# A change to a kernel

A Trainium2 kernel in raw Bass. Each change is traced through the code before it is run; then its result is given, and at the end why.

## The inputs

From the reference program:

~~~python
D_MODEL = 1024
BATCH = 1
SEQ = 512
DEPTH = 1
EPS = 1e-6
NEG_INF = -1e30
FORCE_SCORE = 1e4
N_BRANCH = 3
GMLP_WIDTH = 1024
GMLP_GROUPS = 4
GMLP_GROUP_DIM = GMLP_WIDTH // GMLP_GROUPS
GMLP_CHUNK = 128
NSA_HEADS = 16
NSA_KV_GROUPS = 4
NSA_HEAD_DIM = 64
NSA_HPG = NSA_HEADS // NSA_KV_GROUPS
NSA_Q_WIDTH = NSA_HEADS * NSA_HEAD_DIM
NSA_KV_WIDTH = NSA_KV_GROUPS * NSA_HEAD_DIM
CMP_BLOCK = 32
CMP_STRIDE = 16
CMP_HIDDEN = 256
SEL_BLOCK = 64
SEL_TOP_N = 16
WINDOW = 512
NSA_Q_CHUNK = 64
RNN_WIDTH = 1024
RNN_HEADS = 16
RNN_HEAD_DIM = RNN_WIDTH // RNN_HEADS
CONV_WIDTH = 4
LRU_C = 8.0
D_FF = -(-8 * D_MODEL // (3 * 256)) * 256
IN_SPLITS = (GMLP_WIDTH, GMLP_WIDTH, NSA_Q_WIDTH, 6 * NSA_KV_WIDTH, N_BRANCH * NSA_HEADS, RNN_WIDTH, RNN_WIDTH, N_BRANCH * D_MODEL)
D_IN = sum(IN_SPLITS)
DEPTH_2 = 2
HEAD_DIM = 64
N_HEADS_A = 8
N_HEADS_B = 8
N_KV_HEADS_B = 2
DILATED_BRANCHES = ((128, 1), (512, 4), (2048, 16))
WINDOW_B = 128
REL_BUCKETS = 32
RWKV_HEAD = 64
def setup_inputs(seed=0):
    out = dict(first_inputs(seed))
    for name, value in second_inputs(seed + 1).items():
        if name != "x":
            out[name + "_2"] = value
    return out
def setup_inputs(seed=0):
    import zlib
    import numpy as np
    out = dict(_drawn_inputs(seed))
    spreads = {}
    factors = {'gmlp_ln_b': 2.707,
     'nsa_pe_k': 8.0,
     'rnn_ba': 4.947,
     'rnn_bx': 3.595,
     'attn_sink_2': 8.0,
     'rk_gn_w_2': 2.744,
     'rk_gn_b_2': 6.57,
     'rk_w1_2': 6.127,
     'rk_w2_2': 5.954}
    for name, (base, spread) in spreads.items():
        noise = np.random.default_rng([zlib.crc32(name.encode()), seed]).standard_normal(out[name].shape)
        drawn = base * np.exp(spread * noise) if base else spread * noise
        out[name] = __import__('jax').numpy.asarray(drawn.astype(out[name].dtype))
    for name, factor in factors.items():
        out[name] = (out[name] * factor).astype(out[name].dtype)
    return out
~~~

## The kernel

This version passes the check below. Parts that the changes do not touch are left out, as marked.

~~~python
import math
import numpy as np
import concourse.bass as bass
from concourse import mybir
F32 = mybir.dt.float32
F32R = mybir.dt.float32r
BF16 = mybir.dt.bfloat16
ALU = mybir.AluOpType
ACT = mybir.ActivationFunctionType
AX = mybir.AxisListType
P = 128
S = 512
D = 1024
NB = D // P
QT = S // P
PIECE = 2048
UNIT = 1024
RING = 3
# ... lines 19 to 22 left out
NFF = DFF // P
HFF = NFF // 2
# ... lines 25 to 29 left out
CH = 64
# ... lines 31 to 40 left out
RAW = ("wk1", "wv1")
# ... lines 42 to 53 left out
PIECES, PIECE0, SPLIT, SPLIT0 = [], {}, [], {}
for _name, _total in STREAM:
    PIECE0[_name] = len(PIECES)
    if _name not in RAW:
        SPLIT0[_name] = len(SPLIT)
    for _a in range(0, _total, PIECE):
        if _name not in RAW:
            SPLIT += [(_name, len(PIECES), _b) for _b in range(0, min(PIECE, _total - _a), UNIT)]
        PIECES.append((_name, _a, min(PIECE, _total - _a)))
GROUP_OF = {n: i for i, names in enumerate(GROUPS) for n in names}
GROUP_END = [max(s for s, (n, _, _) in enumerate(SPLIT) if n in names) + 1 for names in GROUPS]
SEAMS = (("w_o", "w_fi0"), ("w_fo1", "w_a2"), ("w_ao", "w_m100"))
ENTRY = {}
for _, _name in SEAMS:
    ENTRY.update({SPLIT0[_name] - 1 + _j: _j for _j in range(3)})
ENTRY[SPLIT0["w_m110"]] = 1
# ... lines 70 to 80 stand in the diff
NVEC = sum(n for _, n in VECS)
class Signals:
    def __init__(self, nc):
        self.nc, self.sems, self.counts, self.values = nc, {}, {}, {}
# ... lines 85 to 91 left out
    def at(self, *event):
        if self.counting:
            return self.values.get(event)
        return self.values[event]
class Lane:
    def __init__(self, name, e, signals):
        self.name, self.e, self.signals, self.met, self.newest = name, e, signals, {}, None
    def wait_ge(self, mark):
        if mark is None or self.signals.counting:
            return
        sem, value = mark
        if self.met.get(sem.name, 0) < value:
            self.met[sem.name] = value
            self.e.wait_ge(sem, value)
    def up(self, name, *events, by=1):
        s = self.signals
        s.counts[name] = s.counts.get(name, 0) + by
        self.newest = (s.semaphore(name), s.counts[name])
        for event in events:
            s.values[event] = self.newest
        return self.newest[0], by
# ... lines 113 to 122 left out
def memory(nc, I, out):
    g = Core()
    g.I, g.out, g.sig = I, out, Signals(nc)
    g.at = g.sig.at
    base = -(-nc.sbuf_base // 64) * 64
    g.psum = [nc.alloc_psum_tensor(f"bank{i}", [P, 512], F32) for i in range(4)]
    g.psum_pair = nc.alloc_psum_tensor("banks4_5", [P, 1024], F32)[:, :]
    g.psum += [g.psum_pair[:, 0:512], g.psum_pair[:, 512:1024]]
    g.psum += [nc.alloc_psum_tensor(f"bank{i}", [P, 512], F32) for i in range(6, 8)]
    g.bank_of, g.bank_last, g.turn, g.rotating = {}, {}, 0, ROT
    def area(name, at, n, dtype=F32):
        assert at + n <= (nc.sbuf_usable_end - base) // 4, (name, at, n)
        return nc.alloc_sbuf_tensor_at(name, [P, n], dtype, offset=base + 4 * at)[:, :]
    def pair(name, at, n):
        return [area(f"{name}_hi", at, n, F32R), area(f"{name}_lo", at + n, n, F32R)]
    def three(ap, b):
        return ap.rearrange("p (a b) -> p a b", b=b)
# ... lines 140 to 143 left out
        t.name, t.weights, t.last, t.kt, t.nx, t.next = name, weights, weights[-1], kt, next_norm, next_weights
# ... lines 145 to 147 left out
    class Shelf:
        def __init__(self, name, at, size):
            self.ap, self.top, self.size = area(name, at, size), 0, size
        def take(self, n):
            a = self.ap[:, self.top:self.top + n]
            self.top += n
            assert self.top <= self.size, (self.top, self.size)
            return a
        def take3(self, a, b):
            return three(self.take(a * b), b)
# ... lines 158 to 161 left out
    W0 = SLOT0 + 6 * UNIT
    END = 53200
    g.ring = area("ring", RING0, RING * PIECE)
    g.slots = [g.ring[:, i * PIECE:(i + 1) * PIECE] for i in range(RING)]
    k = Shelf("consts", CONST0, n_const)
    g.vec_t = k.take(NVEC)
    g.vec, at = {}, 0
# ... lines 169 to 176 left out
    g.split = pair("weights", SLOT0, 3 * UNIT)
# ... lines 178 to 180 left out
    L.hs = pair("h", W0, NB * S)
# ... lines 182 to 238 left out
    high = [area(f"y_hi{j}", at, NB * S, F32R) for j, at in enumerate((W1 + 2 * NB * S, W1))]
    low = [area(f"y_lo{j}", at, NB * S, F32R) for j, at in enumerate([W0 + c * NB * S for c in (2, 3, 4)] + [W1 + NB * S])]
    L.ys = [[high[c % 2], low[c]] for c in range(4)]
    L.mg = L.ii
    a = Shelf("merge", gate_at, 3 * S)
    L.gt, L.tt = [a.take(S) for _ in range(2)], a.take(S)
    F = Core()
    g.F = F
    F.hs = pair("ffn_h", W0, NB * S)
    F.prs = pair("ffn_p", W0 + 2 * NB * S, HFF * S)
# ... lines 249 to 254 stand in the diff
    W2 = W0 + 2 * NB * S
    a = Shelf("attn", W2, 2 * NB * S + 6 * S + QT * S + QT * P + 16)
    A.qT, A.kT, A.kb = a.take3(NB, S), a.take3(4, S), a.take3(2, S)
    A.VA, A.VB = a.take3(QT, S), a.take3(QT, P)
    outs = W2 + a.top
# ... lines 260 to 262 left out
    a = Shelf("attn_late", W0, 2 * NB * S)
    late = [a.take3(QT, S) for _ in range(4)]
    a = Shelf("attn_heads", W2B, 2 * QT * S + (ATT_SLOTS - 12) * S + 3 * 2 * 8 * QT)
# ... lines 266 to 282 left out
        at = W0 + layer * 2 * NB * S
        M.hs = pair(f"mlp{layer}_h", at, NB * S)
# ... lines 285 to 301 left out
    R.raw = [a.take(S) for _ in range(3)]
# ... lines 303 to 322 left out
    R.sg, R.ta, R.kd = (a.take3(2, S) for _ in range(3))
# ... lines 324 to 346 left out
    R.ys = pair("rwkv_y", W0, NB * S)
    heads_at = W3 + 2 * NB * S
    R.apart = {"ro_unit0": pair("ro_unit0", heads_at + 1208 + S, UNIT), "ro_unit2": pair("ro_unit2", W3 + 4 * UNIT, UNIT),
               "ro_unit3": pair("ro_unit3", W3, UNIT)}
    R.sqs = [R.sq, R.KB[:, 1, :]]
    late_rates = area("last_gate", W0 + 3 * NB * S, 2 * S)
    R.gates = {NB - 2: R.kd, NB - 1: three(late_rates, S)}
    a = Shelf("rwkv_out", heads_at, 2 * D + QT * D)
# ... lines 355 to 360 stand in the diff
    M.t = outcome("mlp0_out", ("w_m200", "w_m201"), HMLP, "rwkv", "w_rr", M.out, M.gains, None, M.relu, R.hT)
    R.t = outcome("rwkv_out", ("w_ro",), NB, "mlp1", "w_m110", rwkv_out, rwkv_gains, g.M[1].hs, stage="rwkv_out")
    M = g.M[1]
    M.t = outcome("mlp1_out", ("w_m210", "w_m211"), HMLP, None, None, M.out, M.gains, None, M.relu)
    return g
def cols(parts, k):
    return [p[:, k * S:(k + 1) * S] for p in parts]
def bank(g, pe, key, i=None):
    if i is None:
        i = g.turn % g.rotating
        g.turn += 1
    if i in g.bank_last:
        pe.wait_ge(g.at("drained", g.bank_last[i]))
    g.bank_last[i] = key
    g.bank_of[key] = i
    return g.psum[i]
def filled(g, lane, key):
    lane.wait_ge(g.at("filled", key))
    return g.psum[g.bank_of[key]]
# ... lines 380 to 384 left out
def raw_unit(g, s):
    name, piece, off = SPLIT[s]
    return piece, g.slots[piece % RING][:, off:off + UNIT]
def halves(g, s):
    if s in ENTRY:
        return g.entry[ENTRY[s]]
    if s - SPLIT0["w_ro"] in APART:
        return g.R.apart[APART[s - SPLIT0["w_ro"]]]
    j = s % 3
    return [q[:, j * UNIT:(j + 1) * UNIT] for q in g.split]
# ... lines 395 to 403 stand in the diff
    act.wait_ge(g.at("landed", piece))
# ... lines 405 to 412 stand in the diff
    hi, lo = halves(g, s)
    lane.wait_ge(g.at("high", s))
    lane.e.tensor_tensor(lo, raw, hi.bitcast(F32), ALU.subtract).then_inc(*lane.up(f"{lane.name}_unit_low", ("low", s)))
# ... lines 416 to 418 left out
def gemm_steps(name, kt, blocks):
    last = GROUP_END[GROUP_OF[name]]
    for nb in blocks:
        late = []
        for n in range(nb * kt, (nb + 1) * kt):
            if n % 8 == 7 and SPLIT0[name] + n // 8 + 3 < last:
                if n < (nb + 1) * kt - 1:
                    yield "unit", SPLIT0[name] + n // 8 + 3
                else:
                    late = [("unit", SPLIT0[name] + n // 8 + 3)]
        yield "block", nb
        yield from late
def token_steps(name, sets):
    last = GROUP_END[GROUP_OF[name]]
# ... lines 433 to 440 left out
def pe_gemm(g, pe, name, kt, blocks, part, ready, reads=False, after=None):
    for nb in blocks:
        key = (name, nb)
        ps = bank(g, pe, key)
        for k in range(kt):
            n = nb * kt + k
            s = SPLIT0[name] + n // 8
            hi, lo = (q[:, (n % 8) * P:(n % 8 + 1) * P] for q in halves(g, s))
            xh, xl = part(nb, k)
            pe.wait_ge(g.at("high", s))
            pe.wait_ge(g.at("low", s))
            for event in ready(nb, k):
                pe.wait_ge(g.at(*event))
            pe.e.matmul(ps[:, :], hi, xh, start=k == 0, stop=False, skip_group_check=True)
            pe.e.matmul(ps[:, :], hi, xl, start=False, stop=False, skip_group_check=True)
            m = pe.e.matmul(ps[:, :], lo, xh, start=False, stop=k == kt - 1, skip_group_check=True)
            if k == kt - 1:
                m.then_inc(*pe.up("pe_block", ("filled", key)))
            elif n % 8 == 7 or (reads and nb == blocks[-1]):
                m.then_inc(*pe.up("pe_part"))
            if n % 8 == 7:
                pe.mark("unit_read", s)
            if reads and nb == blocks[-1]:
                pe.mark("read", name, k)
        if after:
            after(nb)
def pe_token_gemm(g, pe, name, sets, part, ready, begun=0):
    for n in range(sets):
# ... lines 469 to 472 left out
        for k in range(0 if n else begun, NB):
            s = SPLIT0[name] + (n * NB + k) // 2
            hi, lo = (q[:, (k % 2) * 512:(k % 2) * 512 + 512] for q in halves(g, s))
            pe.wait_ge(g.at("high", s))
            pe.wait_ge(g.at("low", s))
            for qt, ps in enumerate(banks):
                for event in ready(k, qt):
                    pe.wait_ge(g.at(*event))
                xh, xl = (p[:, qt * P:(qt + 1) * P] for p in part(k))
# ... lines 482 to 504 left out
def seam_steps(name, kt):
    last = SPLIT0[name] + kt - 1
# ... lines 507 to 518 left out
def pe_out_product(g, pe, ps, name, kt, n, k, q, part, ready, last):
    f = n * kt + k
    s = SPLIT0[name] + f // 2
    hi, lo = (w[:, half_of(f % 2)] for w in halves(g, s))
    xh, xl = (x[:, q * P:(q + 1) * P] for x in part(k))
    pe.wait_ge(g.at("high", s))
    pe.wait_ge(g.at("low", s))
    for event in ready(k):
# ... lines 527 to 551 left out
def pe_half_block(g, pe, t, nb, half):
    key, s, at = (t.next, nb), SPLIT0[t.next] + nb, 2 * P * half
    ps = g.psum[g.bank_of[key]] if half else bank(g, pe, key)
    pe.wait_ge(g.at("high", s))
    pe.wait_ge(g.at("low", s))
    for k in range(NB):
        hi, lo = (w[:, k * P:(k + 1) * P] for w in halves(g, s))
        xh, xl = (x[:, at:at + 2 * P] for x in cols(t.parts, k))
# ... lines 560 to 563 left out
        pe.e.matmul(out, hi, xh, start=k == 0, stop=False, skip_group_check=True)
        pe.e.matmul(out, hi, xl, start=False, stop=False, skip_group_check=True)
# ... lines 566 to 576 left out
    for nb in range(3):
        pe_half_block(g, pe, t, nb, 1)
def pe_out_gemm(g, pe, name, kt, part, ready, t=None):
    for n in range(2):
        banks = [bank(g, pe, (name, (n, q))) for q in range(QT)]
        late = LATE if t and n else 0
        for k, q in [(k, q) for k in range(kt - late) for q in range(QT)] + [(k, q) for q in range(QT) for k in range(kt - late, kt)]:
# ... lines 584 to 587 left out
            hi, lo = (w[:, half_of(f % 2)] for w in halves(g, s))
# ... lines 589 to 612 left out
        ps = bank(g, pe, ("turned", t.nx, q, c), banks[c])
# ... lines 614 to 626 left out
        src, dst = t.out[:, q, half_of(n)], t.junk[q % 2]
    else:
        src, dst = filled(g, act, (t.last, (n, q)))[:, :], t.out[:, q, half_of(n)]
    act.e.activation(dst, src, ACT.Square, accum_out=g.st[:, q, n:n + 1]).then_inc(*act.up("act_norm", ("squared", t.name, n, q)))
# ... lines 631 to 651 left out
        high_part(g, act, (t.nx, q, c), turned_block(g, act, t, q, c), [turned_part(t, p, q, c) for p in t.parts])
def dve_turned(g, dve, t, q, columns=(0, 1)):
    for c in columns:
        low_part(g, dve, (t.nx, q, c), turned_block(g, dve, t, q, c), [turned_part(t, p, q, c) for p in t.parts])
# ... lines 656 to 659 left out
    for what, i in steps:
# ... lines 661 to 676 left out
def act_out(g, act, t):
    for what, i in out_steps(t.last, t.kt, True):
# ... lines 679 to 682 left out
    units = list(first_units(t.next)) if t.next else []
# ... lines 684 to 700 left out
    ps = filled(g, dve, (t.last, (n, q)))
# ... lines 702 to 704 left out
def dve_out_gain(g, dve, t, n, q):
# ... lines 706 to 708 left out
    src = out if t.junk else filled(g, dve, (t.last, (n, q)))[:, :]
    events = () if t.junk else (("drained", (t.last, (n, q))),)
    dve.e.tensor_tensor(out, src, t.gain[:, half_of(n)], ALU.mult).then_inc(*dve.up("dve_drained", ("gained", t.name, n, q), *events))
# ... lines 712 to 715 left out
def dve_stream(g, dve, t, q):
# ... lines 717 to 722 left out
    dve.e.scalar_tensor_tensor(x, t.out[:, q, :], g.st[:, q, 4:5], x, ALU.mult, ALU.add).then_inc(
# ... lines 724 to 734 left out
    for what, i in steps:
# ... lines 736 to 754 left out
def dve_out(g, dve, t):
    for what, i in out_steps(t.last, t.kt, True):
# ... lines 757 to 764 left out
    units = list(first_units(t.next)) if t.next else []
# ... lines 766 to 783 left out
    for q in range(QT if t.junk else 0):
        out = t.out[:, q, half_of(0)]
        pool.wait_ge(g.at("squared", t.name, 0, q))
        pool.e.tensor_tensor(out, out, t.gain[:, half_of(0)], ALU.mult).then_inc(*pool.up("pool_gained", ("gained", t.name, 0, q)))
# ... lines 788 to 794 stand in the diff
def high_part(g, act, key, src, part):
    act.e.activation(part[0], src, ACT.Copy).then_inc(*act.up("act_part_high", ("part_high", key)))
def low_part(g, lane, key, src, part):
    lane.wait_ge(g.at("part_high", key))
    lane.e.tensor_tensor(part[1], src, part[0].bitcast(F32), ALU.subtract).then_inc(
        *lane.up(f"{lane.name}_part_low", ("part_low", key)))
def split_events(key):
    return ("part_high", key), ("part_low", key)
def drain_copy(g, lane, key, dst, src, *events, last=True):
    events = events + ((("drained", key),) if last else ())
    if lane.name == "act":
        return lane.e.activation(dst, src, ACT.Copy).then_inc(*lane.up("act_drained", *events))
    return lane.e.tensor_copy(dst, src).then_inc(*lane.up("dve_drained", *events))
def turns(nb):
    return "act" if nb % 2 else "dve"
def part_of(parts):
    return lambda nb, k: cols(parts, k)
def pe_first_products(g, pe, q):
    L, s = g.L1, SPLIT0["w_v"]
    ps = bank(g, pe, ("w_v", (0, q)))
    pe.wait_ge(g.at("high", s))
    pe.wait_ge(g.at("low", s))
    for part in ("part_high", "part_low"):
        pe.wait_ge(g.at(part, ("pre_mix", q, 0)))
    for k in range(2):
        hi, lo = (w[:, half_of(k)] for w in halves(g, s))
        xh, xl = (x[:, q * P:(q + 1) * P] for x in cols(L.hs, k))
# ... lines 822 to 825 left out
def pe_front(g, pe):
# ... lines 827 to 833 left out
    pe_token_gemm(g, pe, "w_v", 2, lambda k: cols(L.hs, k), lambda k, q: [(part, ("pre_mix", q, k // 4)) for part in ("part_high", "part_low")],
                  begun=2)
# ... lines 836 to 840 left out
        ps = bank(g, pe, ("mixed", fb))
# ... lines 842 to 847 left out
def act_front(g, act):
# ... lines 849 to 851 left out
    units = first_units("w_v")
# ... lines 853 to 865 left out
    for what, i in token_steps("w_v", 2):
# ... lines 867 to 873 left out
    for what, i in gemm_steps("w_u", NB, range(NB)):
# ... lines 875 to 888 left out
def dve_front(g, dve):
    L, st = g.L1, g.L1.st
    dve.wait_ge(g.at("first_gain"))
    units = first_units("w_v")
# ... lines 893 to 905 left out
    for what, i in token_steps("w_v", 2):
# ... lines 907 to 920 left out
    for what, i in gemm_steps("w_u", NB, range(NB)):
# ... lines 922 to 936 left out
        ps = filled(g, dve, ("mixed", fb))
# ... lines 938 to 944 left out
    L, I = g.L1, g.I
# ... lines 946 to 949 left out
    for dst, src in ((g.vec_t, I["vecs"][:, :]), (g.tri, I["tri"][:, :]), (g.bd, I["bd"][:, :])):
        pool.e.dma_start(dst, src).then_inc(*pool.up("consts_landed", ("consts",), by=16))
    for dst, src in ((L.lng, I["ln_g"][0, :].partition_broadcast(P)), (L.lnb, I["ln_b"][0, :].partition_broadcast(P)),
                     (L.wsT, I["wsT"].rearrange("p (a b) -> p a b", b=P)),
                     (L.bsB, I["bs"][0, :].partition_broadcast(P).rearrange("p (a b) -> p a b", b=P))):
# ... lines 955 to 959 left out
def pe_nsa_in(g, pe):
# ... lines 961 to 963 left out
    ps = bank(g, pe, "gates")
    for event in split_events("gate_w"):
        pe.wait_ge(g.at(*event))
    for k in range(NB):
        xh, xl = cols(L.hs, k)
# ... lines 969 to 974 left out
    ps = bank(g, pe, "gates_t")
# ... lines 976 to 981 left out
    what, half = nb // 2, nb % 2
# ... lines 983 to 985 left out
        src = ps[64 * gi:64 * gi + 64, :]
# ... lines 987 to 996 left out
    for what, i in gemm_steps("w_q", NB, range(NB)):
# ... lines 998 to 1002 left out
    for dst, src in ((L.maskb, g.tri), (L.identb, g.ident)):
# ... lines 1004 to 1006 left out
    for what, i in gemm_steps("w_kv", NB, range(8)):
# ... lines 1008 to 1012 left out
    ps = filled(g, act, "gates_t")
# ... lines 1014 to 1019 left out
    for what, i in gemm_steps("w_q", NB, range(NB)):
# ... lines 1021 to 1026 left out
    for what, i in gemm_steps("w_kv", NB, range(8)):
# ... lines 1028 to 1036 left out
    L, I = g.L1, g.I
# ... lines 1038 to 1044 left out
    for kind, (src, name) in enumerate(((L.kc2, "pe_k"), (L.vc2, "pe_v"))):
# ... lines 1046 to 1051 left out
    pairs = src.rearrange("p (n j e) -> p e j n", j=8, e=2)[:, 0]
# ... lines 1053 to 1071 left out
    ps = bank(g, pe, "kc")
# ... lines 1073 to 1077 left out
    for nb in range(NB):
# ... lines 1079 to 1083 left out
    ps = bank(g, pe, "vc")
# ... lines 1085 to 1092 left out
        ps = bank(g, pe, ("cmp", qt))
# ... lines 1094 to 1103 left out
        ps = filled(g, act, ("hid", c))
# ... lines 1105 to 1110 left out
    for what, i in token_steps("w_vt", 1):
# ... lines 1112 to 1117 left out
        key = ("w_vt", (0, qt))
# ... lines 1119 to 1124 left out
    ps = filled(g, dve, "kc")
# ... lines 1126 to 1134 left out
        ps = filled(g, dve, ("cmp", qt))
# ... lines 1136 to 1146 left out
    for what, i in token_steps("w_vt", 1):
# ... lines 1148 to 1153 left out
        key = ("w_vt", (0, qt))
# ... lines 1155 to 1176 left out
    at = 0
# ... lines 1178 to 1200 left out
    key = nsa_split(m)
# ... lines 1202 to 1204 left out
    key = nsa_split(m)
# ... lines 1206 to 1211 left out
        for event in split_events(("nsa_q", hh)) + split_events(("nsa_k", hh // 2, br)):
# ... lines 1213 to 1215 left out
    for qt, at in score_blocks(i):
        for ps in banks:
            end_of = at + (qt + 1) * P
            pe.e.matmul(ps[:, end_of - P:end_of], L.identb, L.maskb, start=at == 0, stop=False, skip_group_check=True)
    for qt, at in score_blocks(i):
# ... lines 1221 to 1228 left out
        for par, ps in enumerate(banks):
# ... lines 1230 to 1235 left out
        ps = bank(g, pe, ("pt", n, i, par))
        for kt, at in weight_blocks(i):
# ... lines 1238 to 1247 left out
    for kt, at in weight_blocks(i):
# ... lines 1249 to 1257 left out
        ps = bank(g, pe, ("cpt", hh, par))
# ... lines 1259 to 1295 left out
        ps = filled(g, act, ("score", n, i, par))
        act.wait_ge(g.at("maximum", n, par, SCORE_SETS[i][-1]))
        for qt, at in score_blocks(i):
# ... lines 1299 to 1305 left out
    key = ("pt", n, i, par)
# ... lines 1307 to 1310 left out
    key = ("cpt", hh, par)
# ... lines 1312 to 1336 left out
        ps = filled(g, dve, ("score", n, i, par))
        if n >= 3:
            dve.wait_ge(g.at("weights_read", n - 3))
        for qt, at in score_blocks(i):
# ... lines 1341 to 1397 left out
        ps = bank(g, pe, ("ri", nb, j))
# ... lines 1399 to 1416 left out
        at = j * NB + nb
# ... lines 1418 to 1437 left out
    for what, i in gemm_steps("w_rg", NB, range(NB)):
# ... lines 1439 to 1445 left out
    for what, i in gemm_steps("w_xr", NB, range(NB)):
# ... lines 1447 to 1457 left out
    for nb in (NB - 3, NB - 2):
# ... lines 1459 to 1463 left out
    for nb in range(NB):
# ... lines 1465 to 1523 left out
    for what, i in gemm_steps("w_rg", NB, range(NB)):
# ... lines 1525 to 1528 left out
    for what, i in gemm_steps("w_xr", NB, range(NB)):
# ... lines 1530 to 1544 left out
    for nb in (NB - 3, NB - 2):
# ... lines 1546 to 1549 left out
    L, I = g.L1, g.I
# ... lines 1551 to 1587 left out
    key = (f"w_mb{c}", 2 * n)
# ... lines 1589 to 1592 left out
        for what, i in gemm_steps(f"w_mb{c}", NB, range(2 * NB)):
# ... lines 1594 to 1610 left out
def dve_weighed(g, dve, c, n):
# ... lines 1612 to 1616 left out
    if c == 0:
        dve.e.tensor_tensor(L.mg[:, n, :], ps[:, :], L.gt[n % 2], ALU.mult).then_inc(
            *dve.up("dve_drained", ("drained", key), ("gate_read", c, n), ("merged", c, n)))
        return
    dve.e.tensor_tensor(L.tt, ps[:, :], L.gt[n % 2], ALU.mult).then_inc(*dve.up("dve_drained", ("drained", key), ("gate_read", c, n)))
    dve.wait_ge(dve.newest)
    dve.e.tensor_tensor(L.mg[:, n, :], L.mg[:, n, :], L.tt, ALU.add).then_inc(*dve.up("dve_merged", ("merged", c, n)))
# ... lines 1624 to 1650 left out
def pool_merge(g, pool):
    L = g.L1
    pool.wait_ge(g.at("scan", NB - 1))
    pool.e.dma_start(g.x, g.I["x"].rearrange("(q p) d -> p q d", p=P)).then_inc(*pool.up("x_landed", ("x_again",), by=16))
    pool.wait_ge(g.at("read", "w_mb1", NB - 1))
# ... lines 1656 to 1718 stand in the diff
    A = g.A
    def after(nb):
        if nb == 4:
            pe.wait_ge(g.at("table_loaded"))
# ... lines 1723 to 1726 left out
    pe_gemm(g, pe, "w_a2", NB, range(3, 14), part_of(A.hs), lambda nb, k: (), after=after)
# ... lines 1728 to 1742 left out
def act_attn_in(g, act):
    A = g.A
    fence(g, act, "ffn")
    for what, i in gemm_steps("w_a2", NB, range(14)):
        if what == "unit":
            act_unit(g, act, i)
        elif turns(i) == "act":
            ps = filled(g, act, ("w_a2", i))
            if i < 8:
                act.e.activation(A.qT[:, i, :], ps[:, :], ACT.Copy, scale=0.125).then_inc(
# ... lines 1753 to 1765 left out
def dve_attn_in(g, dve):
    A = g.A
    fence(g, dve, "ffn")
    for what, i in gemm_steps("w_a2", NB, range(14)):
# ... lines 1770 to 1773 left out
        elif turns(i) == "dve":
            ps = filled(g, dve, ("w_a2", i))
            if i < 8:
                dve.e.tensor_scalar(A.qT[:, i, :], ps[:, :], 0.125, None, ALU.mult).then_inc(
                    *dve.up("dve_drained", ("drained", ("w_a2", i))))
# ... lines 1779 to 1782 left out
            for gi in range(2):
                for c in range(2):
                    drain_copy(g, dve, ("w_a2", i), A.kb[64 * c:64 * c + 64, gi, :], ps[64 * gi:64 * gi + 64, :],
                               last=gi == 1 and c == 1)
# ... lines 1787 to 2114 left out
EARLY = {"pe": (0, 1, 1, 1, 2, 3, 3, 3), "act": (1, 1, 2, 3, 5, 8, 8, 12), "dve": (0, 1, 1, 1, 2, 3, 5, 7)}
# ... lines 2116 to 3230 left out
def sp_scan(g, sp):
    R = g.R
    src = g.I["rk2"].rearrange("p (a n) -> p a n", a=4)
    def load(b, name, dst, a):
        sp.e.dma_start(dst[b % 2], src[:, a:a + 2, b * P:(b + 1) * P]).then_inc(*sp.up(f"{name}_landed{b % 2}", (name, b), by=16))
    sp.wait_ge(g.at("filled", ("w_rk", NB - 1)))
# ... lines 3237 to 3241 left out
    for b in range(2, NB):
        sp.wait_ge(g.at("wd_read", b - 2))
        load(b, "wd", R.wd, 0)
        if b >= 4:
            sp.wait_ge(g.at("wg_read", b - 4))
            load(b - 2, "wg", R.wg, 2)
    sp.wait_ge(g.at("wg_read", NB - 4))
    load(NB - 2, "wg", R.wg, 2)
    yield
    sp.wait_ge(g.at("wg_read", NB - 3))
    load(NB - 1, "wg", R.wg, 2)
def sp_program(g, sp):
    for q in range(QT):
        sp.e.dma_start(g.x[:, q, :], g.I["x"][q * P:(q + 1) * P, :]).then_inc(*sp.up(f"x_first_landed{q}", ("x_loaded", q), by=16))
# ... lines 3256 to 3276 stand in the diff
            next(gates, None)
        if 0 <= i - ro < RING:
            sp.wait_ge(g.at("advanced", NB - RING + i - ro))
        sp.e.dma_start(g.slots[i % RING][:, 0:n], g.I[name][:, a:a + n]).then_inc(*sp.up(f"weights_landed{i % RING}", ("landed", i), by=16))
    for q in range(QT):
        sp.wait_ge(g.at("stream_new", "mlp1_out", q))
        sp.e.dma_start(g.out[q * P:(q + 1) * P, :], g.x[:, q, :]).then_inc(*sp.up("out_stored", ("out",), by=16))
    sp.wait_ge(g.at("out"))
def program(nc, I, out):
    g = memory(nc, I, out)
    engines = (("pe", pe_program), ("act", act_program), ("dve", dve_program), ("pool", pool_program), ("sp", sp_program))
# ... lines 3288 to 3407 left out
~~~

## The check

Each version is built for the chip and then run in the instruction-level simulator with its race detector on. The run must end, and the outputs must be finite and agree with the reference within bounds. A version can fail by a data race, a semaphore race, a deadlock, NaN or inf, wrong values, a read of memory that it has not written, or a refusal by the build. The simulator fills memory that was never written with NaN and refuses most reads of bytes that still belong to an earlier tile.

## Change 1, to the kernel above

~~~diff
--- before.py
+++ after.py
@@ -70,11 +70,42 @@
 APART = {0: "ro_unit0", 2: "ro_unit2", 3: "ro_unit3", 7: "ro_unit2"}
 def ringed(s):
     return s not in ENTRY and s - SPLIT0["w_ro"] not in APART
-def before_in_ring(s):
-    s -= 3
-    while s >= 0 and not ringed(s):
-        s -= 3
-    return s
+OPERANDS = ("A11", "S2", "S1", "A12", "S3", "A22")
+AHEAD = 4
+WINO = {"w_fi0": range(3, HFF), "w_fi1": range(HFF)}
+SEQ, PLACE, FREED = {}, {}, {}
+def operand_order(pairs):
+    seq = []
+    for p in pairs:
+        for op in OPERANDS:
+            if op == "S1" and p != pairs[0]:
+                seq.append((p - 1, "S4"))
+            seq.append((p, op))
+    return seq + [(pairs[-1], "S4")]
+def wino_piece(piece):
+    name, a, _ = PIECES[piece]
+    return (name, a // PIECE) if name in WINO and a // PIECE in WINO[name] else None
+def slot_tables():
+    held = {}
+    for s, (name, piece, _) in enumerate(SPLIT):
+        if wino_piece(piece):
+            if s % 2 or wino_piece(piece)[1] != WINO[name][0]:
+                continue
+            SEQ[name], at, spare = operand_order(WINO[name]), 2 * (s % 3), -len(WINO[name]) * 5 % 6
+            PLACE[name] = []
+            for n, (p, op) in enumerate(SEQ[name]):
+                if op == "S1" and p != WINO[name][0] and spare:
+                    at, spare = at + 1, spare - 1
+                PLACE[name].append(at % 6)
+                FREED[(name, n)] = held.get(at % 6, ())
+                held[at % 6] = (("product", name, n),)
+                at += 1
+            assert not spare
+            continue
+        FREED[s] = tuple(dict.fromkeys(held.get(2 * (s % 3), ()) + held.get(2 * (s % 3) + 1, ())))
+        if ringed(s):
+            held[2 * (s % 3)] = held[2 * (s % 3) + 1] = (("unit_read", s),)
+slot_tables()
 VECS = [("conv_w", 32), ("conv_b", 8), ("rnn_ba", 8), ("rnn_bx", 8), ("rnn_lam", 8), ("pe_k", 16), ("pe_v", 16),
         ("mu_prev", 48), ("mu_next", 48), ("k_k", 8), ("k_a", 8), ("r_k", 8), ("gn_w", 8), ("gn_b", 8),
         ("w0", 16), ("a0", 16), ("rk_gain", 8)]
@@ -249,6 +280,19 @@
     a = Shelf("ffn", W0 + 2 * NB * S + 2 * HFF * S, END - W0 - 2 * NB * S - 2 * HFF * S)
     F.sg, F.px = ([a.take(S) for _ in range(2)] for _ in range(2))
     ffn_out, ffn_gains = a.take3(QT, D), a.take(2 * D)
+    F.raw3 = three(ffn_out[:, 0, :], S // 2)
+    F.T, F.raws, at = {}, {"T3": F.raw3}, W0 + 2 * NB * S + 2 * HFF * S + a.top
+    for name in ("T1", "T2", "T4"):
+        F.T[name] = [three(area(f"ffn_{name}_{part}", at + j * 1024, 1024, F32R), S // 2) for j, part in ((1, "hi"), (0, "lo"))]
+        F.raws[name] = three(area(f"ffn_{name}_raw", at, 1024), S // 2)
+        at += 2048
+    quarter = [three(p, S) for p in F.hs]
+    F.T.update({f"B{r + 1}{c + 1}": [p[:, 4 * r:4 * r + 4, 256 * c:256 * c + 256] for p in quarter] for r in range(2) for c in range(2)})
+    F.T["T3"] = F.T["B12"]
+    a = Shelf("ffn_parts", at, END - at)
+    F.s2 = a.take(512)
+    F.r, F.u2 = ([a.take(256) for _ in range(2)] for _ in range(2))
+    F.u3 = a.take(256)
     A = Core()
     g.A = A
     A.hs = pair("attn_h", W0, NB * S)
@@ -355,6 +399,7 @@
     rwkv_out, rwkv_gains = a.take3(QT, D), a.take(2 * D)
     L.t = outcome("merge", ("w_o",), NB, "pre_ffn", "w_fi0", by_tokens(L.yA), L.yB[:, 0:4, :].rearrange("p a b -> p (a b)"), F.hs,
                   stage="merge")
+    F.t_first = "pre_ffn"
     F.t = outcome("ffn", ("w_fo0", "w_fo1"), HFF, "attn", "w_a2", ffn_out, ffn_gains, A.hs, F.sg, stage="ffn")
     A.t = outcome("attn_out", ("w_ao",), NB, "mlp0", "w_m100", attn_out, attn_gains, g.M[0].hs, stage="attn_out")
     M = g.M[0]
@@ -395,9 +440,9 @@
 def entry_free(s):
     first = [SPLIT0[name] - 1 for _, name in SEAMS]
     b = NB - 1
+    fi1 = ("product", "w_fi1", len(SEQ["w_fi1"]) - 1)
     return {first[0]: (("read", "w_mb2", b),), first[0] + 1: (("read", "w_mb2", b),), first[0] + 2: (("merged", 2, b),),
-            first[1]: (("unit_read", first[0]),), first[1] + 1: (("unit_read", first[0] + 1),),
-            first[1] + 2: (("unit_read", first[0] + 2),),
+            first[1]: (fi1,), first[1] + 1: (fi1,), first[1] + 2: (fi1,),
             SPLIT0["w_m110"]: (("filled", ("o_gate", b, 1)), ("masked_products", b, 1), ("unit_added", b, 1), ("advanced", b - 1))}.get(s, ())
 def act_unit(g, act, s):
     piece, raw = raw_unit(g, s)
@@ -405,8 +450,8 @@
     if s in ENTRY:
         for event in entry_free(s):
             act.wait_ge(g.at(*event))
-    elif before_in_ring(s) >= 0:
-        act.wait_ge(g.at("unit_read", before_in_ring(s)))
+    for event in () if s in ENTRY else FREED.get(s, ()):
+        act.wait_ge(g.at(*event))
     act.e.activation(halves(g, s)[0], raw, ACT.Copy).then_inc(*act.up("act_unit_high", ("high", s)))
 def low_unit(g, lane, s):
     piece, raw = raw_unit(g, s)
@@ -788,7 +833,7 @@
 def first_part_copies(g, lane, t):
     for what, i in out_steps(t.weights[0], t.kt, False):
         if what == "unit":
-            act_unit(g, lane, i) if lane.name == "act" else low_unit(g, lane, i)
+            split_next(g, lane, i)
         elif turns(i[1]) == lane.name:
             key = (t.weights[0], i)
             drain_copy(g, lane, key, t.out[:, i[1], half_of(i[0])], filled(g, lane, key)[:, :], ("first_part", t.name, *i))
@@ -1656,63 +1701,308 @@
     pool_gains(g, pool, L.t)
     pool_out(g, pool, L.t)
     end(g, pool, "merge")
+MOVING = {"A11": "B11", "S2": "T2", "S1": "T1", "A12": "B21", "A22": "T4", "S3": "T3", "S4": "B22"}
+BANK = {"A11": "x", "A12": "x", "S2": "y", "S3": "y", "S1": "a", "S4": "a", "A22": "b"}
+def operand_halves(g, name, n):
+    at = PLACE[name][n] * 512
+    return [q[:, at:at + 512] for q in g.split]
+def operand_raw(g, name, p, op):
+    raw = g.slots[(PIECE0[name] + p) % RING]
+    return g.F.s2 if op == "S2" else raw[:, {"A11": 0, "S1": 0, "A12": 512, "S4": 512, "S3": 1024, "A22": 1536}[op]:][:, 0:512]
+def piece_split(i):
+    if not wino_piece(i):
+        return [(part, s) for s in range(len(SPLIT)) if SPLIT[s][1] == i for part in ("high", "low")]
+    name, p = wino_piece(i)
+    return [(part, (name, p, op)) for op in OPERANDS + ("S4",) for part in ("high", "low")]
+def act_operand(g, act, name, n):
+    p, op = SEQ[name][n]
+    if op in ("A11", "A12", "A22"):
+        act.wait_ge(g.at("landed", PIECE0[name] + p))
+    else:
+        act.wait_ge(g.at("sum", name, p, op))
+    for event in FREED[(name, n)]:
+        act.wait_ge(g.at(*event))
+    act.e.activation(operand_halves(g, name, n)[0], operand_raw(g, name, p, op), ACT.Copy).then_inc(
+        *act.up("act_unit_high", ("high", (name, p, op))))
+def dve_operand(g, dve, name, n):
+    p, op = SEQ[name][n]
+    hi, lo = operand_halves(g, name, n)
+    dve.wait_ge(g.at("high", (name, p, op)))
+    dve.e.tensor_tensor(lo, operand_raw(g, name, p, op), hi.bitcast(F32), ALU.subtract).then_inc(
+        *dve.up("dve_unit_low", ("low", (name, p, op))))
+def split_next(g, lane, s):
+    name, piece, _ = SPLIT[s]
+    first, split = (act_unit, act_operand) if lane.name == "act" else (low_unit, dve_operand)
+    if not wino_piece(piece):
+        first(g, lane, s)
+        return
+    n = 2 * (s - SPLIT0[name] - 2 * WINO[name][0])
+    for i in range(n, min(n + 2, AHEAD + (lane.name == "act"))):
+        split(g, lane, name, i)
+def split_ahead(g, lane, name, n):
+    seq = SEQ[name]
+    first, split = (act_unit, act_operand) if lane.name == "act" else (low_unit, dve_operand)
+    m = n + AHEAD + (lane.name == "act")
+    if m < len(seq):
+        split(g, lane, name, m)
+    elif (m - len(seq)) % 2:
+        first(g, lane, SPLIT0[name] + 2 * HFF + (m - len(seq)) // 2)
+def pool_sum(g, pool, name, p, op):
+    def raw(q):
+        return operand_raw(g, name, p, q)
+    i = PIECE0[name] + p
+    pool.wait_ge(g.at("landed", i))
+    if op == "S3":
+        pool.e.tensor_tensor(raw("S3"), raw("A11"), raw("S3"), ALU.subtract).then_inc(*pool.up("pool_sum", ("sum", name, p, op)))
+        return
+    before = wino_before(name, p)
+    if op == "S2" and before:
+        pool.wait_ge(g.at("low", before + ("S2",)))
+        pool.wait_ge(g.at("sum", *before, "S4"))
+    pool.wait_ge(g.at("sum", name, p, "S3" if op == "S2" else "S2"))
+    if op == "S1":
+        pool.wait_ge(g.at("high", (name, p, "A11")))
+        pool.wait_ge(g.at("low", (name, p, "A11")))
+        pool.e.tensor_tensor(raw("S1"), g.F.s2, raw("A11"), ALU.add).then_inc(*pool.up("pool_sum", ("sum", name, p, op)))
+        return
+    if op == "S4":
+        pool.wait_ge(g.at("high", (name, p, "A12")))
+        pool.wait_ge(g.at("low", (name, p, "A12")))
+        pool.e.tensor_tensor(raw("S4"), raw("A12"), g.F.s2, ALU.subtract).then_inc(*pool.up("pool_sum", ("sum", name, p, op)))
+        return
+    pool.e.tensor_tensor(g.F.s2, raw("A22"), raw("S3"), ALU.subtract).then_inc(*pool.up("pool_sum", ("sum", name, p, op)))
+def wino_before(name, p):
+    if p > WINO[name][0]:
+        return name, p - 1
+    return {"w_fi0": None, "w_fi1": ("w_fi0", HFF - 1)}[name]
+def pool_sums(g, pool, name):
+    for p in WINO[name]:
+        pool_sum(g, pool, name, p, "S3")
+        if p > WINO[name][0]:
+            pool_sum(g, pool, name, p - 1, "S4")
+        for op in ("S2", "S1"):
+            pool_sum(g, pool, name, p, op)
+    pool_sum(g, pool, name, WINO[name][-1], "S4")
+def pe_wino(g, pe, name):
+    F = g.F
+    last = WINO[name][-1]
+    for n, (p, op) in enumerate(SEQ[name]):
+        key, begun = (name, p, BANK[op]), op in ("A12", "S3", "S4")
+        ps = g.psum[g.bank_of[key]] if begun else bank(g, pe, key)
+        ps = ps[:, 0:256]
+        pe.wait_ge(g.at("high", (name, p, op)))
+        pe.wait_ge(g.at("low", (name, p, op)))
+        if MOVING[op] in ("T1", "T2", "T3", "T4"):
+            pe.wait_ge(g.at("turned_high", MOVING[op]))
+            pe.wait_ge(g.at("turned_low", MOVING[op]))
+        if begun:
+            pe.wait_ge(g.at({"A12": "r", "S3": "u2", "S4": "c22"}[op], name, p))
+        hi, lo = operand_halves(g, name, n)
+        xh, xl = F.T[MOVING[op]]
+        for k in range(4):
+            w = slice(k * P, k * P + P)
+            pe.e.matmul(ps, hi[:, w], xh[:, k, :], start=k == 0 and not begun, stop=False, skip_group_check=True)
+            pe.e.matmul(ps, hi[:, w], xl[:, k, :], start=False, stop=False, skip_group_check=True)
+            m = pe.e.matmul(ps, lo[:, w], xh[:, k, :], start=False, stop=k == 3, skip_group_check=True)
+        m.then_inc(*pe.up("pe_product", ("product", name, n), ("done", name, p, op)))
+def wino_bank(g, lane, name, p, op):
+    lane.wait_ge(g.at("done", name, p, op))
+    return g.psum[g.bank_of[(name, p, BANK[op])]][:, 0:256]
+def ffn_before(j, nb, n=2):
+    nb -= n
+    return (j, nb) if nb >= 0 else (j - 1, HFF + nb) if j else None
+def buffer_of(j, nb):
+    return (j * HFF + nb) % 2
 def pe_ffn(g, pe):
     F = g.F
-    pe_gemm(g, pe, "w_fi0", NB, range(3, 2 * HFF), part_of(F.hs), lambda nb, k: ())
+    pe_gemm(g, pe, "w_fi0", NB, range(3, 6), part_of(F.hs), lambda nb, k: ())
+    pe_wino(g, pe, "w_fi0")
     pe_out_gemm(g, pe, "w_fo0", HFF, lambda k: cols(F.prs, k), lambda k: split_events(("ffn", 0, k)))
     pe.mark("ffn_read", 0)
-    pe_gemm(g, pe, "w_fi1", NB, range(2 * HFF), part_of(F.hs), lambda nb, k: ())
+    pe_wino(g, pe, "w_fi1")
     pe_seam_gemm(g, pe, "w_fo1", HFF, lambda k: cols(F.prs, k), lambda k: split_events(("ffn", 1, k)), F.t)
+def act_silu(g, act, j, nb, src, at, *events):
+    if ffn_before(j, nb):
+        act.wait_ge(g.at("silu_read", *ffn_before(j, nb)))
+    act.e.activation(g.F.sg[buffer_of(j, nb)][:, at], src, ACT.Silu).then_inc(*act.up("act_silu", *events))
+def act_ffn_high(g, act, j, nb):
+    act.wait_ge(g.at("product_split", j, nb))
+    if j:
+        act.wait_ge(g.at("ffn_read", 0))
+    high_part(g, act, ("ffn", j, nb), g.F.px[buffer_of(j, nb)], cols(g.F.prs, nb))
+def act_turn_high(g, act, name, *events):
+    act.wait_ge(g.at("turned_raw", name))
+    for event in events:
+        act.wait_ge(g.at(*event))
+    act.e.activation(g.F.T[name][0], g.F.raws[name], ACT.Copy).then_inc(*act.up("act_part_high", ("turned_high", name)))
+def act_ffn_wino(g, act, j):
+    F, name = g.F, f"w_fi{j}"
+    for n, (p, op) in enumerate(SEQ[name] + [(None, None)] * 3):
+        before = SEQ[name][n - 1] if 0 < n <= len(SEQ[name]) else (None, None)
+        if before[1] == "A11":
+            q = before[0]
+            ps = wino_bank(g, act, name, q, "A11")
+            if q - 2 >= WINO[name][0]:
+                act.wait_ge(g.at("u3", name, q - 2))
+            elif j:
+                act.wait_ge(g.at("u3", "w_fi0", HFF - 1))
+            act.e.activation(F.r[q % 2], ps, ACT.Copy).then_inc(*act.up("act_first", ("r", name, q)))
+        if before[1] == "A12":
+            q = before[0]
+            act_silu(g, act, j, q, wino_bank(g, act, name, q, "A12"), slice(0, 256), ("silu_first", j, q), ("drained", (name, q, "x")))
+        if n < len(SEQ[name]):
+            split_ahead(g, act, name, n)
+        if n == len(SEQ[name]):
+            act_unit(g, act, SPLIT0[name] + 2 * HFF + 2)
+        if n >= 2 and n < len(SEQ[name]) + 2 and SEQ[name][n - 2][1] == "S4":
+            q = SEQ[name][n - 2][0]
+            act.wait_ge(g.at("c12", name, q))
+            act_silu(g, act, j, q, F.sg[buffer_of(j, q)][:, 256:512], slice(256, 512), ("silu", j, q))
+        if n >= 3 and SEQ[name][n - 3][1] == "S4":
+            act_ffn_high(g, act, j, SEQ[name][n - 3][0])
 def act_ffn(g, act):
     F = g.F
     fence(g, act, "merge")
-    for j in range(2):
-        name = f"w_fi{j}"
-        for what, i in gemm_steps(name, NB, range(2 * HFF)):
-            nb = i // 2
-            if what == "unit":
-                act_unit(g, act, i)
-            elif i % 2 == 0:
-                if j or nb >= 2:
-                    act.wait_ge(g.at("silu_read", *((j, nb - 2) if nb >= 2 else (j - 1, HFF - 2 + (nb + HFF) % 2))))
-                act.e.activation(F.sg[nb % 2], filled(g, act, (name, i))[:, :], ACT.Silu).then_inc(
-                    *act.up("act_silu", ("silu", j, nb), ("drained", (name, i))))
+    u = SPLIT0["w_fi0"]
+    for nb in range(3):
+        for i in (2 * nb, 2 * nb + 1):
+            if i % 2 == 0:
+                act_silu(g, act, 0, nb, filled(g, act, ("w_fi0", i))[:, :], slice(0, S), ("silu", 0, nb), ("drained", ("w_fi0", i)))
             else:
-                act.wait_ge(g.at("product", j, nb))
-                if j:
-                    act.wait_ge(g.at("ffn_read", 0))
-                high_part(g, act, ("ffn", j, nb), F.px[nb % 2], cols(F.prs, nb))
-        if j == 0:
-            first_part_copies(g, act, F.t)
+                act_ffn_high(g, act, 0, nb)
+            if i == 0:
+                act_turn_high(g, act, "T1")
+            if i == 1:
+                act_turn_high(g, act, "T2", ("unit_read", u))
+            if i == 3:
+                act_turn_high(g, act, "T4", ("unit_read", u + 1))
+            split_next(g, act, u + 3 + i)
+    act_turn_high(g, act, "T3", ("filled", ("w_fi0", 5)))
+    act_ffn_wino(g, act, 0)
+    first_part_copies(g, act, F.t)
+    act_ffn_wino(g, act, 1)
     act_seam(g, act, F.t, seam_steps("w_fo1", HFF))
     end(g, act, "ffn")
+def dve_ffn_free(g, dve, j, nb):
+    if ffn_before(j, nb):
+        for event in split_events(("ffn",) + ffn_before(j, nb)):
+            dve.wait_ge(g.at(*event))
+def dve_turn(g, dve, name, first, second, third=None, events=()):
+    F = g.F
+    raw = F.raws[name]
+    for event in events:
+        dve.wait_ge(g.at(*event))
+    (a, b), ops = first, (ALU.subtract, ALU.add, ALU.subtract)
+    for q, op in zip((b, second, third), ops):
+        if q is None:
+            continue
+        dve.e.tensor_tensor(raw, a, q, op).then_inc(*dve.up("dve_turned", ("turned_raw", name)))
+        dve.wait_ge(dve.newest)
+        a = raw
+def dve_turn_low(g, dve, name):
+    dve.wait_ge(g.at("turned_high", name))
+    hi, lo = g.F.T[name]
+    dve.e.tensor_tensor(lo, g.F.raws[name], hi.bitcast(F32), ALU.subtract).then_inc(*dve.up("dve_part_low", ("turned_low", name)))
+def dve_ffn_product(g, dve, j, nb):
+    sg, x = g.F.sg[buffer_of(j, nb)], g.F.px[buffer_of(j, nb)]
+    dve.wait_ge(g.at("silu", j, nb))
+    dve.wait_ge(g.at("silu_first", j, nb))
+    dve.wait_ge(g.at("c22", f"w_fi{j}", nb))
+    dve.e.tensor_tensor(x, x, sg, ALU.mult).then_inc(*dve.up("dve_drained", ("product_split", j, nb), ("silu_read", j, nb)))
+def dve_ffn_low(g, lane, j, nb):
+    low_part(g, lane, ("ffn", j, nb), g.F.px[buffer_of(j, nb)], cols(g.F.prs, nb))
+def dve_ffn_wino(g, dve, j):
+    F, name = g.F, f"w_fi{j}"
+    for n in range(len(SEQ[name]) + 4):
+        before = SEQ[name][n - 1] if 0 < n <= len(SEQ[name]) else (None, None)
+        q = before[0]
+        if before[1] == "S3":
+            ps = wino_bank(g, dve, name, q, "S3")
+            dve.wait_ge(g.at("r", name, q))
+            if wino_before(name, q):
+                dve.wait_ge(g.at("c21", *wino_before(name, q)))
+            dve.e.tensor_tensor(F.u3, ps, F.r[q % 2], ALU.add).then_inc(
+                *dve.up("dve_wino", ("u3", name, q), ("drained", (name, q, "y"))))
+            dve_ffn_free(g, dve, j, q)
+            ps = wino_bank(g, dve, name, q, "S1")
+            dve.wait_ge(g.at("u3", name, q))
+            dve.e.tensor_tensor(F.px[buffer_of(j, q)][:, 256:512], ps, F.u3, ALU.add).then_inc(*dve.up("dve_wino", ("c22", name, q)))
+        if before[1] == "A22":
+            ps = wino_bank(g, dve, name, q, "A22")
+            dve.e.tensor_tensor(F.px[buffer_of(j, q)][:, 0:256], ps, F.u3, ALU.add).then_inc(
+                *dve.up("dve_wino", ("c21", name, q), ("drained", (name, q, "b"))))
+        if before[1] == "S2":
+            ps = wino_bank(g, dve, name, q, "S2")
+            dve.wait_ge(g.at("r", name, q))
+            dve.e.tensor_tensor(F.u2[q % 2], ps, F.r[q % 2], ALU.add).then_inc(*dve.up("dve_wino", ("u2", name, q)))
+        if before[1] == "S4":
+            ps = wino_bank(g, dve, name, q, "S4")
+            if ffn_before(j, q):
+                dve.wait_ge(g.at("silu_read", *ffn_before(j, q)))
+            dve.wait_ge(g.at("u2", name, q))
+            dve.e.tensor_tensor(F.sg[buffer_of(j, q)][:, 256:512], ps, F.u2[q % 2], ALU.add).then_inc(
+                *dve.up("dve_wino", ("c12", name, q), ("drained", (name, q, "a"))))
+        if n < len(SEQ[name]):
+            split_ahead(g, dve, name, n)
+        if n == len(SEQ[name]):
+            low_unit(g, dve, SPLIT0[name] + 2 * HFF + 2)
+        if 3 <= n < len(SEQ[name]) + 3 and SEQ[name][n - 3][1] == "S4":
+            dve_ffn_product(g, dve, j, SEQ[name][n - 3][0])
+        if 4 <= n and SEQ[name][n - 4][1] == "S4":
+            dve_ffn_low(g, dve, j, SEQ[name][n - 4][0])
 def dve_ffn(g, dve):
     F = g.F
     fence(g, dve, "merge")
-    for j in range(2):
-        name = f"w_fi{j}"
-        for what, i in gemm_steps(name, NB, range(2 * HFF)):
-            nb = i // 2
-            if what == "unit":
-                low_unit(g, dve, i)
-            elif i % 2 == 1:
-                ps = filled(g, dve, (name, i))
-                dve.wait_ge(g.at("silu", j, nb))
-                if nb >= 2 or j:
-                    before = (j, nb - 2) if nb >= 2 else (j - 1, HFF - 2 + (nb + HFF) % 2)
-                    for event in split_events(("ffn",) + before):
-                        dve.wait_ge(g.at(*event))
-                dve.e.tensor_tensor(F.px[nb % 2], ps[:, :], F.sg[nb % 2], ALU.mult).then_inc(
-                    *dve.up("dve_drained", ("drained", (name, i)), ("product", j, nb), ("silu_read", j, nb)))
-                low_part(g, dve, ("ffn", j, nb), F.px[nb % 2], cols(F.prs, nb))
-        if j == 0:
-            first_part_copies(g, dve, F.t)
+    u, T = SPLIT0["w_fi0"], {name: [q.bitcast(F32) for q in pair] for name, pair in F.T.items()}
+    for q in range(QT):
+        for c in range(2):
+            for event in split_events((F.t_first, q, c)):
+                dve.wait_ge(g.at(*event))
+    dve_turn(g, dve, "T1", (T["B12"][0], T["B11"][0]), T["B12"][1], T["B11"][1])
+    split_next(g, dve, u + 3)
+    dve_turn(g, dve, "T2", (T["B22"][0], F.raws["T1"]), T["B22"][1])
+    for nb in range(3):
+        x = F.px[buffer_of(0, nb)]
+        if nb == 1:
+            dve_turn(g, dve, "T4", (T["B21"][0], F.raws["T2"]), T["B21"][1], events=(("unit_read", u),))
+        ps = filled(g, dve, ("w_fi0", 2 * nb + 1))
+        dve.wait_ge(g.at("silu", 0, nb))
+        dve_ffn_free(g, dve, 0, nb)
+        dve.e.tensor_tensor(x, ps[:, :], F.sg[buffer_of(0, nb)], ALU.mult).then_inc(
+            *dve.up("dve_drained", ("drained", ("w_fi0", 2 * nb + 1)), ("product_split", 0, nb), ("silu_read", 0, nb)))
+        if nb == 1:
+            dve_turn_low(g, dve, "T1")
+            dve_turn_low(g, dve, "T2")
+        dve_ffn_low(g, dve, 0, nb)
+        if nb < 2:
+            split_next(g, dve, u + 4 + 2 * nb)
+            split_next(g, dve, u + 5 + 2 * nb)
+        else:
+            split_next(g, dve, u + 8)
+        if nb == 1:
+            dve_turn_low(g, dve, "T4")
+    dve_turn_low(g, dve, "T3")
+    dve_ffn_wino(g, dve, 0)
+    first_part_copies(g, dve, F.t)
+    dve_ffn_wino(g, dve, 1)
     dve_seam(g, dve, F.t, seam_steps("w_fo1", HFF))
     end(g, dve, "ffn")
 def pool_ffn(g, pool):
     F = g.F
     fence(g, pool, "merge")
     pool_gains(g, pool, F.t)
+    hi, lo = ({name: F.T[name][j].bitcast(F32) for name in ("B12", "B22")} for j in range(2))
+    for q in range(QT):
+        for c in range(2):
+            for event in split_events((F.t_first, q, c)):
+                pool.wait_ge(g.at(*event))
+    a = hi["B22"]
+    for q, op in ((hi["B12"], ALU.subtract), (lo["B22"], ALU.add), (lo["B12"], ALU.subtract)):
+        pool.e.tensor_tensor(F.raw3, a, q, op).then_inc(*pool.up("pool_turned", ("turned_raw", "T3")))
+        pool.wait_ge(pool.newest)
+        a = F.raw3
+    pool_sums(g, pool, "w_fi0")
+    pool_sums(g, pool, "w_fi1")
     pool_out(g, pool, F.t)
     end(g, pool, "ffn")
 def pe_attn_in(g, pe):
@@ -3256,21 +3546,16 @@
         if q == 0:
             sp.e.dma_start(g.L1.pre.next_gain, g.I["gains"][0, :].partition_broadcast(P)).then_inc(
                 *sp.up("first_gain_landed", ("first_gain",), by=16))
-    units = {}
-    for s, (_, piece, _) in enumerate(SPLIT):
-        units.setdefault(piece, []).append(s)
     order, ro = list(range(len(PIECES))), PIECE0["w_ro"]
     order[ro:ro + 5] = [ro, ro + 1, ro + 3, ro + 4, ro + 2]
     gates = sp_scan(g, sp)
     for i in order:
         name, a, n = PIECES[i]
         if i >= RING:
-            if i - RING in units:
-                for s in units[i - RING]:
-                    sp.wait_ge(g.at("high", s))
-                    sp.wait_ge(g.at("low", s))
-            else:
+            if PIECES[i - RING][0] in RAW:
                 sp.wait_ge(g.at("raw_read", i - RING))
+            for event in () if PIECES[i - RING][0] in RAW else piece_split(i - RING):
+                sp.wait_ge(g.at(*event))
         if i == ro:
             next(gates)
         if i == ro + 1:
~~~

### Trace

1. Hunks in order.
 - Tables: `before_in_ring` goes. `OPERANDS`, `AHEAD`, `WINO`, `SEQ`, `PLACE`, `FREED` arrive, dividing `g.split` into six half-slots of 512 columns.
 - `memory`: adds T1, T2, T4 (hi, lo, raw), T3 over B12, `raw3` in `ffn_out`, `s2`, `r`, `u2`, `u3`.
 - `F.t_first`: the key prefix of the turned input.
 - `entry_free`, `act_unit`: waits now come from `FREED` and from the last `w_fi1` product.
 - `first_part_copies`: units go through `split_next`.
 - FFN programs: PE, Act, DVE and Pool run seven products per gate/up pair instead of eight block pairs.
 - `sp_program`: a ring slot is reloaded after `piece_split` events.

2. Is the algebra right? S3 = A11−A21, S2 = A22−S3, S1 = s2+A11, S4 = A12−s2. `dve_turn` gives T1 = B12−B11, T2 = B22−T1, T4 = B21−T2; Pool gives T3 = B22−B12. These are the Winograd forms with T4's sign flipped. Bank x: P1, copied to `r`, then +P2 = C11. Bank y: P6, `u2` = P6+r, then +P7, `u3` = y+r. Bank a: P5, c22 = P5+u3, then +P3, c12 = a+u2. Bank b: c21 = P4+u3, which the flipped sign makes a sum. Values close.

3. Accumulation in a bank: `start=k == 0 and not begun` leaves the bits set for the second product. Each key has its own bank through `bank`, and each output is columns 0:256. A12 waits for "r", S3 for "u2" and S4 for "c22", so the Act and DVE reads finish before PE resumes that bank. This meets the Trainium skill's PSUM rule on two engines in one bank.

4. Raw ring: S1 overwrites A11's raw columns. Pool waits for high and low of A11 first, and has already formed S3 in its own order with a chain of "sum" waits. S4 over A12 waits likewise. `s2` is rewritten only after `low` of the previous S2 and the previous S4 sum. The ring slot is reloaded only after all seven operands' high and low. No early overwrite here.

5. T buffers: T1's raw shares columns with its lo, and `dve_turn_low` rewrites it in place after `turned_high`. T2 reads raw T1 before that, and T4 reads raw T2 before T2's low. T3's hi overwrites B12 after ("filled", ("w_fi0", 5)), the last block GEMM. What else lies under the T areas depends on left-out lines.

6. Slot tables. DFF = 2816 per the reference's `D_FF`, so NFF = 22 and HFF = 11. `w_fi0` has 8 transformed pairs, `w_fi1` has 11. With n pairs there are 7n operands, and `-len(WINO[name]) * 5 % 6` is (−40)%6 = 2 for n = 8 and (−55)%6 = 5 for n = 11. The assert passes: 7 and 10 pairs are available to absorb the gaps. Total advance: 56+2 = 58 ≡ 4 mod 6, and 77+5 = 82 ≡ 4 mod 6.

7. Where does the next ordinary unit stand? Unit s uses half-slots 2·(s%3) and +1. Suppose the even s in the first piece is that piece's first unit, s0, so at0 = 2·(s0%3). The next unit is `SPLIT0[name] + 2 * HFF`, 2n units later: 16 or 22, both ≡ 1 mod 3. So it takes at0+2 and at0+3. The last operand lies at offset 57 ≡ 3 (or 81 ≡ 3), the one before it at offset 2. The gaps occur only in early pairs. Thus FREED for the first `w_fo` unit names the products of the last two operands.

8. `operand_order` ends ..., S1, A12, S3, A22, S4. With N = len(seq): S3 is N−3, A22 is N−2, S4 is N−1. So the first `w_fo` unit waits for ("product", name, N−1), S4's product. Is that wait issued before work that S4 needs?
 - Act: `split_ahead` has m = n+5. At n = N−4, m−N = 1, so `act_unit` of the first `w_fo` unit is issued, waiting for product N−1.
 - DVE: m = n+4. At n = N−3, m−N = 1, so `low_unit` of the same unit is issued: `lane.wait_ge(g.at("high", s))`.
 - PE for S4: `begun`, waits for ("c22", name, p).
 - DVE's c22 is issued when `before[1] == "S3"`, n−1 = N−3, hence n = N−2, after its n = N−3 `low_unit`.
 Cycle: high(unit) → product S4 → c22 → DVE past low(unit) → high(unit). All four queues are in order, so nothing can overtake.

9. Does the parity test change this? `if s % 2 ...: continue` picks the even unit of the first piece. If SPLIT0 is odd, that is the second unit, at0 = 2·((s0+1)%3), and the next unit is 15 (or 21) units later, at at0+0. It then shares slots with offsets 0 and 1, operands N−4 and N−3 (A12, S3). Act at N−4 waits for S3's product, which needs u2, given by DVE at n = N−6. That closes. The second unit waits for S4 at Act's n = N−2, and DVE's c22 at N−2 precedes its `low_unit` at N−1. So the odd case does not jam.

10. The parity of SPLIT0["w_fi0"] is in left-out lines. But `w_fo0` has HFF·2 half-units (`s = SPLIT0[name] + f // 2`, kt = 11), so 11 units, and `w_fi0` has 22. If `w_fo0` and `w_fi1` follow in stream order, as `split_ahead` and the seam imply, SPLIT0["w_fi1"] differs by 33. Exactly one of the two is even. The cycle of step 8 appears in `w_fi0` or in `w_fi1`, whichever is even.

11. Could an earlier mark satisfy the waits? `("product", name, n)` is given only by PE's increment after that product, and `Lane.wait_ge` skips only values already met on that lane. Act cannot have met the last count of `pe_product` for this name. `dve_unit_low` and `act_unit_high` have single producers. The cycle stands.

12. Remaining places: `split_next` at the start issues operands 0 to 3 (DVE) and 0 to 4 (Act), and `split_ahead` continues from 4 and 5, with no gap or repeat. `ffn_before` and `buffer_of` alternate over 11 blocks consistently. `entry_free` waiting for the last `w_fi1` product is late but reached only after the loops.

13. Weighing: the arithmetic, bank use and buffer reuse close where printed. The slot phase does not: the next stream's first unit lands on the last two operands' half-slots, and its split is queued ahead of the DVE sum that the last product needs. No schedule avoids this in whichever half has the even start. The forecast is a deadlock in the FFN, with Act, DVE and PE each waiting.

Verdict before the run: it deadlocks (chance of passing: 6 in 100).

### Result

The version failed with a data race.

~~~text
RaceCondition: Single-core race (core 0)
WRITE(ffn_parts_98) without proper synchronization with prior op READ(entry2_lo_59) which is PE instruction #3929, but this WRITE is only synchronized with PE instructions through #3902.
Prior Instruction I-4828 :  PE Matmult out=[dt.float32@banks4_5_set+768:[[1024, 128], [1, 256]]] in=[dt.float32r@ffn_h_hi_84_set+256:[[4096, 128], [1, 256]], dt.float32r@entry2_lo_59_set:[[1024, 128], [1, 128]]] start_tensor_calc=False stop_tensor_calc=False tile_size=(128, 128) tile_position=(0, 0) 
Current Instruction I-28927 :  PL TensorTensor wait:S[pool_sum]>=1 out=[dt.float32@ffn_parts_98_set:[[2200, 128], [1, 512]]] in=[dt.float32@ring_49_set+3584:[[6144, 128], [1, 512]], dt.float32@ring_49_set+3072:[[6144, 128], [1, 512]]] op=AluOpType.subtract  update:S[pool_sum]++1
~~~

## Trying a fix

Pool instruction I-28927 writes `ffn_parts` columns 0 to 511, which is `F.s2`: the S2 sum of pair 3, with `pool_sum` at 1. PE instruction #3929 (I-4828) reads `entry2_lo`, and Pool has seen PE only through #3902. `ENTRY` gives entry 2 to unit `SPLIT0["w_fi0"] + 1`. The new `F.s2` overlaps it, and `pool_sum` has no `unit_read` wait there; Act's T4 copy has one. A repair can supply that wait at the first S2 write; Pool's later `s2` writes stand behind it in its queue, and the `r`, `u2` and `u3` writes follow completed products.

Steps 8 to 10 also hold. Advance 7n + (-5n mod 6) is 2n mod 6, whereas 2n ordinary units advance 4n, and `s % 2` shifts an odd start. Starting at the first transformed unit with spare 3n mod 6 aligns both streams.

~~~diff
--- before.py
+++ after.py
@@ -90,7 +90,7 @@
     for s, (name, piece, _) in enumerate(SPLIT):
         if wino_piece(piece):
-            if s % 2 or wino_piece(piece)[1] != WINO[name][0]:
+            if s != SPLIT0[name] + 2 * WINO[name][0]:
                 continue
-            SEQ[name], at, spare = operand_order(WINO[name]), 2 * (s % 3), -len(WINO[name]) * 5 % 6
+            SEQ[name], at, spare = operand_order(WINO[name]), 2 * (s % 3), len(WINO[name]) * 3 % 6
             PLACE[name] = []
             for n, (p, op) in enumerate(SEQ[name]):
@@ -1757,4 +1757,6 @@
         return
     before = wino_before(name, p)
+    if op == "S2" and not before:
+        pool.wait_ge(g.at("unit_read", SPLIT0[name] + 1))
     if op == "S2" and before:
         pool.wait_ge(g.at("low", before + ("S2",)))
~~~

The first S2 now follows PE's last read of entry 2, and PE reaches that read without a Pool sum. The gaps become 0 and 3, totals 56 and 80. The first three `w_fo` units then wait for products N-5, N-3 and N-1, all issued after the DVE sums they need. The remaining risk is another overlap under the T areas, whose addresses rest partly on left-out lines, or a value error not yet reached. Passing is somewhat more likely than not. Chance of passing: 66 in 100.

The patched version passed the check.

The run confirms that the patched order is free of the race and runs to the end; it was not run on a chip. The added wait cures the race and gives up the overlap of Pool's first S2 sum with PE's block 1. The two changed table lines were never run alone, and no run showed the deadlock. Its argument supposes that `w_fi1` follows `w_fo0`, which rests on left-out lines.

## Why change 1 failed

The deciding rule, from the Trainium skill's overview, is that engines run independently and synchronise only through semaphores. Before the change there was no `F.s2`, and `pool_ffn` made no sums, so no Pool sum could reach the old weights during the half blocks. A chip could load damaged weights (not run).

The two changed table lines rest on a second rule. Each engine's queue is in order, so a split may be queued ahead of a DVE sum only if the product that frees its slot does not need that sum. In the patched tables the slot of the first `w_fo` unit waits for nothing later than the last pair's S1 product.

The trace in hindsight. Step 5 stopped short. It left the matter at "What else lies under the T areas depends on left-out lines" and never asked what lay under `F.s2`. Step 4 closed `s2` only against its own earlier uses, so its "No early overwrite here." was false for the first S2 sum.

Printed waits pointed to the old tenant: `act_turn_high(g, act, "T4", ("unit_read", u + 1))`, while the event named for T4's raw is only unit u, though DVE has by then also waited for block 1 to be filled. By those names `entry2` lies under T4's hi and not under its raw. A 2048-column pair, if contiguous like the other pairs, then runs on into `ffn_parts`, directly behind T4.

The deadlock of steps 8 to 10 is sound by the printed lines, if `w_fi1` follows `w_fo0` as step 10 supposes. It was not run, because the race comes first.

Step 13's "buffer reuse close where printed" was false.

To carry over. When scratch is newly placed over memory that an older buffer may still hold, find that buffer's last reader and check that every engine's first write to the shared bytes, Pool's included, is ordered after it, directly or through other waits. A wait on a neighbouring new buffer can point to the old reader.
